# A change to a kernel

A Trainium2 kernel in raw Bass. Each change is traced through the code before it is run; then its result is given, and at the end why.

## The inputs

From the reference program:

~~~python
D_MODEL = 1024
BATCH = 1
SEQ = 512
DEPTH = 2
DEC_BATCH = 8
DEC_SEQ = 8
PAST_LEN = 2048
PAGE_SIZE = 128
N_MIXERS = 2
N_ATTN_LAYERS = (DEPTH + 1) // 2
N_GLA_LAYERS = DEPTH // 2
EPS = 1e-6
WINDOW = 128
HEAD_DIM = 64
N_HEADS = D_MODEL // HEAD_DIM
N_KV_HEADS = 4
GROUP = N_HEADS // N_KV_HEADS
Q_DIM = N_HEADS * HEAD_DIM
KV_DIM = N_KV_HEADS * HEAD_DIM
GLA_HEADS = 4
GLA_DK = D_MODEL // 2
GLA_DV = D_MODEL
GLA_DK_HEAD = GLA_DK // GLA_HEADS
GLA_DV_HEAD = GLA_DV // GLA_HEADS
GLA_GATE_RANK = 16
GLA_GATE_NORMALIZER = 16.0
GLA_CHUNK = 64
GLA_IN_DIM = 2 * GLA_DK + 2 * GLA_DV + GLA_GATE_RANK
D_FF = -(-(8 * D_MODEL) // (3 * 256)) * 256
kernel_name = 'swa_gla_hybrid_decode_step'
_drawn_inputs = setup_inputs
def setup_inputs(seed: int = 0) -> dict:
    key = jax.random.key(seed)
    ks = jax.random.split(key, 18)
    f32 = jnp.float32
    nrm = lambda k, shape, scale: jax.random.normal(k, shape, f32) * scale
    return {
        'x_prompt': nrm(ks[0], (BATCH, SEQ, D_MODEL), 1.0),
        'x_sample': nrm(ks[1], (DEC_BATCH, DEC_SEQ, D_MODEL), 1.0),
        'cache_k': nrm(ks[2], (N_ATTN_LAYERS, DEC_BATCH, WINDOW, N_KV_HEADS, HEAD_DIM), 1.0),
        'cache_v': nrm(ks[3], (N_ATTN_LAYERS, DEC_BATCH, WINDOW, N_KV_HEADS, HEAD_DIM), 1.0),
        'state_gla': nrm(ks[4], (N_GLA_LAYERS, DEC_BATCH, GLA_HEADS, GLA_DK_HEAD, GLA_DV_HEAD), 1.0),
        'norm_mix': 1.0 + nrm(ks[5], (DEPTH, D_MODEL), 0.05),
        'norm_ffn': 1.0 + nrm(ks[6], (DEPTH, D_MODEL), 0.05),
        'norm_final': 1.0 + nrm(ks[7], (D_MODEL,), 0.05),
        'w_attn_in': nrm(ks[8], (N_ATTN_LAYERS, D_MODEL, Q_DIM + 2 * KV_DIM), D_MODEL ** -0.5),
        'w_attn_out': nrm(ks[9], (N_ATTN_LAYERS, Q_DIM, D_MODEL), Q_DIM ** -0.5),
        'attn_sinks': nrm(ks[10], (N_ATTN_LAYERS, N_HEADS), 0.5),
        'w_gla_in': nrm(ks[11], (N_GLA_LAYERS, D_MODEL, GLA_IN_DIM), D_MODEL ** -0.5),
        'w_gla_gate_up': nrm(ks[12], (N_GLA_LAYERS, GLA_GATE_RANK, GLA_DK), GLA_GATE_RANK ** -0.5),
        'b_gla_gate': nrm(ks[13], (N_GLA_LAYERS, GLA_DK), 0.1),
        'gla_out_norm': 1.0 + nrm(ks[14], (N_GLA_LAYERS, GLA_DV_HEAD), 0.05),
        'w_gla_out': nrm(ks[15], (N_GLA_LAYERS, GLA_DV, D_MODEL), GLA_DV ** -0.5),
        'w_ffn_in': nrm(ks[16], (DEPTH, D_MODEL, 2 * D_FF), D_MODEL ** -0.5),
        'w_ffn_out': nrm(ks[17], (DEPTH, D_FF, D_MODEL), D_FF ** -0.5),
    }
def setup_inputs(seed=0):
    import zlib
    import numpy as np
    out = dict(_drawn_inputs(seed))
    spreads = {}
    factors = {}
    for name, (base, spread) in spreads.items():
        noise = np.random.default_rng([zlib.crc32(name.encode()), seed]).standard_normal(out[name].shape)
        drawn = base * np.exp(spread * noise) if base else spread * noise
        out[name] = __import__('jax').numpy.asarray(drawn.astype(out[name].dtype))
    for name, factor in factors.items():
        out[name] = (out[name] * factor).astype(out[name].dtype)
    return out
~~~

## The kernel

This version passes the check below. Parts that the changes do not touch are left out, as marked.

~~~python
from contextlib import ExitStack
import numpy as np
import concourse.bass as bass
from concourse import mybir
F32 = mybir.dt.float32
FR = mybir.dt.float32r
BF16 = mybir.dt.bfloat16
U8 = mybir.dt.uint8
WIDTH = {F32: 4, FR: 4, BF16: 2, U8: 1}
ALU = mybir.AluOpType
ACT = mybir.ActivationFunctionType
P = 128
D = 1024
KC = D // P
NP_TOK = 512
NB, NT = 8, 8
NS_TOK = NB * NT
N = NP_TOK + NS_TOK
H = N // 2
NQB = NP_TOK // P
TT = NQB + 1
WIN = 128
HD = 64
NKV, GRP = 4, 4
CTX = WIN + NT
GH, DK, DV = 4, 128, 256
CH = 64
NCH = NP_TOK // CH
FF = 2816
FC = FF // P
RANK = 16
EPS = 1e-6
NEG = -1.0e30
SLOPES = np.exp2(-8.0 * np.arange(1, NKV * GRP + 1, dtype=np.float32) / np.float32(NKV * GRP)).astype(np.float32)
B_V0, B_K, B_Q, B_O0 = 0, 2, 4, 12
B_F1 = [20, 121]
B_F2 = [64, 165]
B_VG, B_GATE, B_VG2, B_HEAD, B_O1 = 88, 92, 93, 97, 113
NBLK = 189
YS = 320
HI_PARTS = [(0, B_F1[0] + 2, True), (B_F1[0] + 2, B_F2[0] + 24, False),
            (B_F2[0] + 24, B_F1[1] + 2, True), (B_F1[1] + 2, NBLK, False)]
STAGE = 4
RING = 2
N_CONST, N_ATTC, N_GLAC = 11, 4, 4
class Tally:
    def __init__(self, sem, keys):
        self.sem = sem
        self.value = {k: i + 1 for i, k in enumerate(keys)}
        self.seen = 0
    def __getitem__(self, key):
        return self.value[key]
    def one(self, *key):
        self.seen += 1
        key = key[0] if len(key) == 1 else key
        assert self.value[key] == self.seen, (key, self.value[key], self.seen)
        return 1
class Chain:
    def __init__(self, eng, sem):
        self.eng, self.sem, self.n = eng, sem, 0
    def link(self, ins):
        self.n += 1
        ins.then_inc(self.sem, 1)
        self.eng.wait_ge(self.sem, self.n)
def tiles_in_order():
    out = [("K", 0), ("K", 1)] + [("Q", n) for n in range(8)] + [("gate", 0), ("q", 0), ("k", 0)]
    for h in range(GH):
        out += head_blocks(h)
    return out
def head_blocks(h):
    return [[("q", 1), ("k", 1), ("r", 0), ("r", 1)], [("q", 2), ("k", 2), ("r", 2), ("r", 3)],
            [("q", 3), ("k", 3), ("r", 4), ("r", 5)], [("r", 6), ("r", 7)]][h]
def gla_tensor_events():
    out = [("z", 0)]
    for h in range(GH):
        out += [("z", h + 1)] if h + 1 < GH else []
        out += [(w, h - 1) for w in ("y0", "y1", "ys")] if h else []
        out += [(w, h) for w in ("at", "ats", "ke", "kes", "u0", "u1", "u2", "u3", "o0", "o1", "os",
                                 "v0", "v1", "v2", "v3")]
    return out + [(w, GH - 1) for w in ("y0", "y1", "ys")]
def gla_vector_events():
    out = [(w, 0) for w in ("z", "la", "scan", "d1", "d2", "q1", "k1", "k2", "q2")]
    for h in range(GH):
        n = h + 1 < GH
        out += ([("yt", h - 1), ("lo", h - 1)] if h else []) + ([("z", h + 1)] if n else [])
        out += [(w, h) for w in ("at", "ats", "qm", "km")] + ([("la", h + 1), ("scan", h + 1)] if n else [])
        out += [("sa", h), ("sb", h)] + ([(w, h + 1) for w in ("d1", "d2", "q1", "k1", "k2")] if n else [])
        out += [(w, h) for w in ("v", "rs", "on")] + ([("q2", h + 1)] if n else [])
    return out + [("yt", GH - 1), ("lo", GH - 1)]
def gla_scalar_events():
    out = [(w, 0) for w in ("abs", "exp", "ln", "e1", "e2", "ek", "dec", "e3")]
    for h in range(GH):
        n = h + 1 < GH
        out += ([("hi", h - 1)] if h else []) + ([(w, h + 1) for w in ("abs", "exp", "ln")] if n else [])
        out += [("ke", h)] + ([(w, h + 1) for w in ("e1", "e2", "ek", "dec")] if n else [])
        out += [(w, h) for w in ("og", "sq", "rt")] + ([("e3", h + 1)] if n else [])
    return out + [("hi", GH - 1)]
def raw(ap):
    return ap.bitcast(F32)
def build(nc, io):
    with ExitStack() as es:
        def sem(name):
            return es.enter_context(nc.semaphore(name))
        arena = es.enter_context(nc.sbuf_tensor("arena", [P, 212800], U8))
        here = [16512]
        def at(name, off, shape, dt=F32):
            return nc.alloc_sbuf_tensor_at(name, shape, dt, offset=off)
        def take(nbytes):
            off = here[0]
            here[0] += (nbytes + 31) // 32 * 32
            return off
        def sb(name, shape, dt=F32):
            return at(name, take(int(np.prod(shape[1:])) * WIDTH[dt]), shape, dt)
        x = sb("x", [P, KC, N])
        xhi = sb("xhi", [P, KC, N], FR)
        xlo = sb("xlo", [P, KC, N], FR)
        wst = sb("wst", [P, STAGE, 1024])
        whi = sb("whi", [P, RING, 1024], FR)
        wlo = sb("wlo", [P, RING, 1024], FR)
# ... lines 120 to 123 left out
        ident = sb("ident", [P, P])
        mean1 = sb("mean1", [P, P])
        gains = sb("gains", [P, 5, KC])
# ... lines 127 to 129 left out
        epsc, zero = epsz[:, 0:1], epsz[:, 1:2]
        sinkp = sb("sinkp", [P, 8, 2])
# ... lines 132 to 153 left out
        QT = at("QT", r1, [P, 8, N])
        KT = at("KT", r1 + 18432, [P, 2, N])
        V = at("V", r1 + 23040, [P, TT, 256])
        OS = at("OS", r1 + 28160, [P, 2, 256])
# ... lines 158 to 163 left out
        SC = at("SC", tail + 8192, [P, 2, 2, 260])
        silr = at("silr", hhi_at, [P, KC, N])
        QK = at("QK", hlo_at, [P, KC, N])
        VG = at("VG", r1, [P, TT, D])
# ... lines 168 to 175 left out
        AT = at("AT", r2 + 9216, [P, TT, P])
        S = at("S", r2 + 11776, [P, NCH, DV])
        qm = at("qm", r2 + 19968, [P, NB, NB, NT])
        km = at("km", r2 + 22016, [NS_TOK, NB, P])
        og = at("og", r2 + 26112, [P, TT, DV])
        rz = at("rz", tail, [P, N])
        S0 = at("S0", tail + 2304, [P, NB, DV])
        cm = at("cm", tail + 10496, [P, 4 * P], U8)
        cms = at("cms", tail + 11008, [NS_TOK, NS_TOK], U8)
        eye8 = at("eye8", tail + 11072, [P, NB, NB])
        scanm = at("scanm", tail + 11328, [P, N], BF16)
        QS = sq
        gd = sq
        junk = acc
        ps = es.enter_context(nc.psum_tensor("ps", [P, 8, 512], F32))
        s_x = [sem("x_loaded0"), sem("x_loaded1")]
        s_const = sem("constants_loaded")
        s_attc = sem("attention_tables_loaded")
        s_glac = sem("gla_tables_loaded")
        s_out = sem("outputs_stored")
        arrived = [sem(f"weights_arrived{i}") for i in range(STAGE)]
        zeroed = sem("zero_written")
        hi_split = sem("weights_hi_split")
        act_split = sem("weights_hi_split_by_scalar")
        w_split = sem("weights_split")
        w_used = sem("blocks_done")
        x_new, sq_done, hi_done = sem("x_updated"), sem("squares_done"), sem("x_hi_done")
        acc_done, lo_done = sem("squares_added"), sem("x_lo_done")
# ... lines 204 to 220 left out
        ga = Tally(sem("gla_scalar"), gla_scalar_events())
        v_read = Tally(sem("v_tiles_read"), [(part, t) for part in range(3) for t in range(TT)])
        block = es.enter_context(nc.Block())
        def pair(b):
            return ps[:, b:b + 2, 0:H]
        def cols(t, c):
            return t[:, c, :].rearrange("p (a n) -> p a n", a=2)
        def halves(t):
            return t[:, :].rearrange("p (a n) -> p a n", a=2)
        @block.sync
        def _(sp):
            w = io["w_blocks"]
            for n in range(STAGE):
                sp.dma_start(wst[:, n, :], w[n]).then_inc(arrived[n], 16)
            def load(n, slot):
                sp.wait_ge(w_split, n - (STAGE - 1))
                sp.dma_start(wst[:, slot, :], w[n]).then_inc(arrived[slot], 16)
            with sp.Fori(1, NBLK // STAGE) as r:
                for slot in range(STAGE):
                    load(r * STAGE + slot, slot)
            for n in range(NBLK // STAGE * STAGE, NBLK):
                load(n, n % STAGE)
            for c in range(KC):
                sp.wait_ge(y_done, c + 1)
                sp.dma_start(io["y"][:, c, :], x[:, c, :]).then_inc(s_y, 16)
            sp.wait_ge(s_y, 16 * KC)
        @block.gpsimd
        def _(pool):
            def split(n, slot, laps, first, own, k):
                if own:
                    pool.wait_ge(arrived[slot], 16 * laps)
                    if not first:
                        pool.wait_ge(w_used, n - (RING - 1))
                    nc.gpsimd.tensor_tensor(whi[:, slot % RING, :], wst[:, slot, :], zero[:, :].broadcast_to([P, 1024]),
                                            ALU.add).then_inc(hi_split, 1)
                pool.wait_ge(hi_split if own else act_split, k)
                nc.gpsimd.tensor_tensor(wlo[:, slot % RING, :], wst[:, slot, :], raw(whi[:, slot % RING, :]),
                                        ALU.subtract).then_inc(w_split, 1)
            nc.gpsimd.memset(zero[:, :], 0.0).then_inc(zeroed, 1)
            pool.wait_ge(zeroed, 1)
            done = {True: 0, False: 0}
            for n0, n1, own in HI_PARTS:
                k0 = done[own] + 1
                laps = (n1 - n0) // STAGE
                head = range(n0, n0 + STAGE) if n0 == 0 else ()
                for n in head:
                    split(n, n % STAGE, 1, n < RING, own, k0 + n - n0)
                m0 = n0 + len(head)
                laps = (n1 - m0) // STAGE
                with pool.Fori(0, laps) as r:
                    for j in range(STAGE):
                        n = m0 + j
                        split(r * STAGE + n, n % STAGE, r + (n // STAGE + 1), False, own, r * STAGE + (k0 + n - n0))
                for n in range(m0 + laps * STAGE, n1):
                    split(n, n % STAGE, n // STAGE + 1, False, own, k0 + n - n0)
                done[own] += n1 - n0
        @block.tensor
        def _(pe):
            mm = nc.tensor.matmul
            def three(out, stat, mov, start, stop):
                mm(out, stat[0], mov[0], start=start, stop=False)
                mm(out, stat[0], mov[1], start=False, stop=False)
                return mm(out, stat[1], mov[0], start=False, stop=stop)
            def feature_block(b, slot, src, c0, nch, first, last, fresh=None, part=None):
                lo, hi = part or (0, nch)
                for c in range(lo, hi):
                    if fresh is not None:
                        pe.wait_ge(lo_done, KC * fresh + c + 1)
                    w = slice(c * P, (c + 1) * P)
                    for a in range(2):
                        s = slice(a * H, (a + 1) * H)
                        ins = three(ps[:, b + a, 0:H], (whi[:, slot, w], wlo[:, slot, w]),
                                    (src[0][:, c0 + c, s], src[1][:, c0 + c, s]),
                                    first and c == 0, last and c == nch - 1)
                return ins
            xs, hs = (xhi, xlo), (hhi, hlo)
            def tile(n, b, src, before=None):
                pe.wait_ge(w_split, n + 1)
                if before is not None:
                    pe.wait_ge(tile_read.sem, tile_read[before])
                feature_block(b, n % RING, src, 0, KC, True, True).then_inc(w_used, 1)
            def norm_sums(k, b, columns):
                pe.wait_ge(acc_done, KC * (k + 1))
                for a in range(2):
                    ins = mm(ps[:, b + a, 0:H], mean1[:, :], acc[:, a * H:(a + 1) * H], start=True, stop=True)
                if columns:
                    for t in range(TT):
                        m = min(P, N - t * P)
                        ins = mm(ps[0:m, 2, 2 * t:2 * t + 2], acc[:, t * P:t * P + m], mean1[:, 0:2],
                                 start=True, stop=True)
                ins.then_inc(norm_mm, 1)
            def v_blocks(n0, nblk, width, fresh=None):
                per = KC // nblk
                for i in range(nblk):
                    n = n0 + i
                    pe.wait_ge(w_split, n + 1)
                    for c in range(per):
                        k = i * per + c
                        if fresh is not None:
                            pe.wait_ge(lo_done, KC * fresh + k + 1)
                        w = slice(c * width, (c + 1) * width)
                        for t in range(TT):
# ... lines 323 to 327 left out
            v_blocks(B_V0, 2, 256, fresh=0)
            pe.wait_ge(s_const, 16 * N_CONST)
            norm_sums(0, 0, True)
            pe.wait_ge(std_done, 1)
# ... lines 332 to 401 left out
            def turn_out(s):
                par = s % 2
                pe.wait_ge(os_done, s - 31)
                if s >= 34:
                    pe.wait_ge(o_lo, 8 + s - 33)
                for t in range(2):
                    ins = mm(ps[:, par, t * P:(t + 1) * P], OS[:, par, t * P:(t + 1) * P], ident[:, :],
                             start=True, stop=True, is_transpose=True)
                ins.then_inc(ot_done, 1)
            for s in range(43):
                n, i = divmod(s, NQB)
                if n + 1 < 8:
                    blk = B_Q + n + 1
                    if i == 0:
                        pe.wait_ge(w_split, blk + 1)
                        pe.wait_ge(tile_read.sem, tile_read["Q", n])
                    ins = feature_block(0, blk % RING, xs, 0, KC, True, True, part=(2 * i, 2 * i + 2))
# ... lines 419 to 476 left out
            def gate_pre(h):
                if h == 0:
                    pe.wait_ge(s_glac, 16 * N_GLAC)
                else:
                    pe.wait_ge(gv.sem, gv["on", h - 2] if h > 1 else gv["z", 0])
                for a in range(2):
                    ins = mm(ps[:, 4 + a, 0:H], wup[:, h, :], gd[0:RANK, a * H:(a + 1) * H], start=True, stop=True)
                ins.then_inc(gp.sem, gp.one("z", h))
# ... lines 485 to 502 left out
            def state_updates(h):
                pe.wait_ge(ga.sem, ga["ke", h])
                pe.wait_ge(gv.sem, gv["ats", h])
                for u, (b, c) in enumerate(((6, 0), (7, 1), (4, 4), (5, 5))):
                    for i in range(2):
                        r = slice(CH * (c % 2), CH * (c % 2) + CH)
                        ins = mm(ps[:, b, i * DV:(i + 1) * DV], ke[r, (c + 2 * i) // 2, :],
                                 VG[r, (c + 2 * i) // 2, h * DV:(h + 1) * DV], start=True, stop=True)
                    ins.then_inc(gp.sem, gp.one(f"u{u}", h))
# ... lines 512 to 533 left out
            def sequence_updates(h):
                pe.wait_ge(gv.sem, gv["km", h])
                for i, b in enumerate((5, 6, 7, 4)):
                    if i == 1:
                        pe.wait_ge(ga.sem, ga["og", h])
                    for e in range(2):
                        ins = mm(ps[:, b, e * DV:(e + 1) * DV], km[:, 2 * i + e, :],
                                 VG[0:NS_TOK, NQB, h * DV:(h + 1) * DV], start=True, stop=True)
                    ins.then_inc(gp.sem, gp.one(f"v{i}", h))
            def turn_outputs(h):
                pe.wait_ge(gv.sem, gv["on", h])
                for d in range(2):
                    for t in range(NQB):
                        ins = mm(ps[:, 6 + d, t * P:(t + 1) * P], og[:, t, d * P:(d + 1) * P], ident[:, :],
                                 start=True, stop=True, is_transpose=True)
                    ins.then_inc(gp.sem, gp.one(f"y{d}", h))
                for d in range(2):
                    ins = mm(ps[:, 5, YS + d * NS_TOK:YS + (d + 1) * NS_TOK], og[0:NS_TOK, NQB, d * P:(d + 1) * P],
                             ident[0:NS_TOK, 0:NS_TOK], start=True, stop=True, is_transpose=True)
                ins.then_inc(gp.sem, gp.one("ys", h))
# ... lines 554 to 557 left out
            def project_out(m, c0, c1):
                if c0 == 0:
                    pe.wait_ge(w_split, B_O1 + m + 1)
                    pe.wait_ge(tile_read.sem, tile_read[last_in[2 * m]])
                pe.wait_ge(gv.sem, gv["lo", (c1 - 1) // 2])
                ins = feature_block(2 * m, (B_O1 + m) % RING, hs, 0, KC, True, True, part=(c0, c1))
                if c1 == KC:
                    ins.then_inc(w_used, 1)
# ... lines 566 to 596 left out
            norm_sums(4, 4, False)
        @block.vector
        def _(dve):
            chain = Chain(dve, v_chain)
            tt, ts, stt = nc.vector.tensor_tensor, nc.vector.tensor_scalar, nc.vector.scalar_tensor_tensor
            def at_chunk(m):
                return m if isinstance(m, int) else bass.ds(m, 1)
            def chunk(t, m):
                return t[:, m, :] if isinstance(m, int) else t[:, bass.ds(m, 1), :]
            def gain(k, m):
                return gains[:, k, m:m + 1] if isinstance(m, int) else gains[:, k, bass.ds(m, 1)]
            def prepare(k, m, first=False):
                dve.wait_ge(sq_done, m + (KC * k + 1))
                if first:
                    if k:
                        dve.wait_ge(norm_mm, k)
                    nc.vector.tensor_copy(acc[:, :], sq[:, :]).then_inc(acc_done, 1)
                else:
                    dve.wait_ge(acc_done, m + KC * k)
                    tt(acc[:, :], acc[:, :], sq[:, :], ALU.add).then_inc(acc_done, 1)
                if k < 4:
                    dve.wait_ge(hi_done, m + (KC * k + 1))
                    stt(chunk(xlo, m), chunk(x, m), gain(k, m), raw(chunk(xhi, m)), ALU.mult,
                        ALU.subtract).then_inc(lo_done, 1)
            def inv_rms(k, columns):
                dve.wait_ge(std_done, k + 1)
                ins = nc.vector.reciprocal(rbc[:, :], std[:, :])
                if columns:
                    nc.vector.reciprocal(rcol[:, 0:NQB], scol[:, 0:NQB])
                    ins = nc.vector.reciprocal(rcol[0:NS_TOK, NQB:TT], scol[0:NS_TOK, NQB:TT])
                ins.then_inc(rbc_done, 1)
                dve.wait_ge(rbc_done, k + 1)
            def read_values(part, last_block, dst, c0, width):
                dve.wait_ge(w_used, last_block + 1)
                for t in range(TT):
                    m = min(P, N - t * P)
                    ts(dst[0:m, t, c0:c0 + width], ps[0:m, 3 + t, 0:width], rcol[0:m, t:t + 1], None,
                       ALU.mult).then_inc(v_read.sem, v_read.one(part, t))
            def read_tile(key, n, b, dst, scale=None):
                dve.wait_ge(w_used, n + 1)
                ins = (tt(dst, pair(b), halves(rbc), ALU.mult) if scale is None else
                       stt(dst, pair(b), scale, halves(rbc), ALU.mult, ALU.mult))
                ins.then_inc(tile_read.sem, tile_read.one(*key))
            for i in range(2):
                dve.wait_ge(s_x[i], 16)
            dve.wait_ge(s_const, 16 * N_CONST)
            for m in range(KC):
                prepare(0, m, m == 0)
            inv_rms(0, True)
            read_values(0, B_V0 + 1, V, 0, 256)
            for t in range(2):
                read_tile(("K", t), B_K + t, 2 * t, cols(KT, t))
            dve.wait_ge(s_attc, 16 * N_ATTC)
            dve.wait_ge(tile_read.sem, tile_read["K", 1])
            nc.vector.tensor_copy(ktx[:, :, :, WIN:CTX],
                                  KT[:, :, NP_TOK:N].rearrange("p t (b k) -> p t b k", b=NB)).then_inc(s_ktx, 1)
            read_tile(("Q", 0), B_Q, 0, cols(QT, 0), HD ** -0.5)
            def biased(s):
                par = s % 2
                if s >= 2:
                    dve.wait_ge(pt_done, s - 1)
                if s < 32:
# ... lines 659 to 666 left out
                    chain.link(ins)
                    ts(nm[:, par, :], mx[:, par, :], -1.0, None, ALU.mult).then_inc(sm_done, 1)
                else:
                    e = s % 2
                    nc.vector.tensor_copy(SC[:, par, 0, CTX:CTX + 1], sinks[:, e:e + 1])
                    dve.wait_ge(sc_done, s + 1)
                    chain.link(nc.vector.tensor_tensor_reduce(
                        SC[:, par, 0, 0:CTX], ps[:, 3 + 2 * par, 0:CTX], sbias[:, e, :],
                        1.0, sinks[:, e:e + 1], ALU.add, ALU.max, mx[:, par, 0:1]))
                    ts(nm[:, par, 0:1], mx[:, par, 0:1], -1.0, None, ALU.mult).then_inc(sm_done, 1)
            def probs(s):
                par = s % 2
# ... lines 679 to 685 left out
                else:
                    chain.link(nc.vector.reciprocal(rd[:, par, 0:1], dn[:, par, 0:1]))
                    chain.link(ts(SC[:, par, 0, 0:CTX], SC[:, par, 0, 0:CTX], rd[:, par, 0:1], None, ALU.mult))
                    tt(pn[:, par, :, :], SC[:, par, 0, WIN:CTX].unsqueeze(1).to_broadcast([P, NB, NT]),
                       bm[:, (s - 32) // 2, :].unsqueeze(2).to_broadcast([P, NB, NT]), ALU.mult).then_inc(pr_done, 1)
            def sample_views(s, t):
                e, pb = s % 2, (s - 32) // 2
                q = slice(HD * e, HD * e + HD)
                src = ps[q, s % 2, t * P:(t + 1) * P].rearrange("p (b g j k) -> p g b j k", b=2, g=2, j=GRP)[:, t]
                tok = slice(NP_TOK + 2 * NT * pb, NP_TOK + 2 * NT * (pb + 1))
                return src, [o[q, GRP * t:GRP * (t + 1), tok].rearrange("p j (b k) -> p b j k", b=2)
                             for o in (hhi, hlo)]
            for s in range(43):
# ... lines 699 to 713 left out
                if s >= 5 and (s - 5) % NQB == 0 and (s - 5) // NQB < 8:
                    n = (s - 5) // NQB
                    dve.wait_ge(o_hi, n + 1)
                    tt(hlo[:, n, 0:NP_TOK], ps[:, 2, :], raw(hhi[:, n, 0:NP_TOK]), ALU.subtract).then_inc(o_lo, 1)
                if s >= 34 and s < 42:
                    dve.wait_ge(pv_done, s - 1)
                    if s >= 36:
                        dve.wait_ge(ot_done, s - 35)
                    nc.vector.tensor_copy(OS[:, s % 2, :], ps[:, 2, 0:256]).then_inc(os_done, 1)
                if s >= 35:
                    dve.wait_ge(o_hi, 8 + s - 34)
# ... lines 725 to 728 left out
            def add_projection(b0, k, m):
                dve.wait_ge(w_used, b0 + m + 1)
                tt(cols(x, m), pair(2 * (m % 2)), cols(x, m), ALU.add).then_inc(x_new, 1)
                prepare(k, m, m == 0)
            for m in range(KC):
                add_projection(B_O0, 1, m)
            def ffn(l):
                k = 2 * l + 1
                inv_rms(k, False)
                def hidden(f, first):
                    dve.wait_ge(w_used, f * 2 + (B_F1[l] + 1))
                    if not first:
                        dve.wait_ge(silu_done[l], f)
                    tt(halves(gs), pair(0), halves(rbc), ALU.mult).then_inc(g_read[l], 1)
                    dve.wait_ge(w_used, f * 2 + (B_F1[l] + 2))
                    dve.wait_ge(silu_done[l], f + 1)
                    tt(halves(h32), pair(2), halves(sg), ALU.mult).then_inc(u_read[l], 1)
                    dve.wait_ge(h_hi[l], f + 1)
                    tt(chunk(hlo, f), h32[:, :], raw(chunk(hhi, f)), ALU.subtract).then_inc(h_lo[l], 1)
                hidden(0, True)
                with dve.Fori(1, FC) as f:
                    hidden(f, False)
                def down(m, odd, first):
                    dve.wait_ge(w_used, m * 3 + (B_F2[l] + 3))
                    tt(halves(gs), pair(2 * odd), halves(rbc), ALU.mult).then_inc(d_mul[l], 1)
                    dve.wait_ge(d_mul[l], m + 1)
                    tt(chunk(x, m), gs[:, :], chunk(x, m), ALU.add).then_inc(x_new, 1)
                    prepare(k + 1, m, first and not odd)
                for m in range(2):
# ... lines 758 to 766 left out
            tt(gd[0:RANK, :].rearrange("p (a n) -> p a n", a=2), ps[0:RANK, 0:2, 0:H],
               rbc[0:RANK, :].rearrange("p (a n) -> p a n", a=2),
               ALU.mult).then_inc(tile_read.sem, tile_read.one("gate", 0))
            read_values(2, B_HEAD - 1, VG, 512, 512)
            dve.wait_ge(s_glac, 16 * N_GLAC)
            nc.vector.tensor_copy(cm[:, :], q1[:, 0:NQB * P])
            nc.vector.tensor_copy(cms[:, :], k1[0:NS_TOK, 0:NS_TOK])
            chain.link(nc.vector.tensor_copy(scanm[:, :], q2[:, :]))
            def prompt_view(t):
                return t[:, 0:NP_TOK].rearrange("p (c k) -> p c k", k=CH)
            def sample_view(t):
                return t[:, NP_TOK:N].rearrange("p (c k) -> p c k", k=NT)
            def sig(ins, key, h):
                ins.then_inc(gv.sem, gv.one(key, h))
            def gates(h):
                dve.wait_ge(gp.sem, gp["z", h])
                if h >= 2:
                    dve.wait_ge(gv.sem, gv["lo", h - 2])
                ts(halves(t1), pair(4), bgate[:, h:h + 1], None, ALU.add).then_inc(gv.sem, gv.one("z", h))
            def decay(h):
                dve.wait_ge(ga.sem, ga["ln", h])
                stt(t1[:, :], t1[:, :], 0.0, t2[:, :], ALU.min, ALU.subtract).then_inc(gv.sem, gv.one("la", h))
                dve.wait_ge(gv.sem, gv["la", h])
                nc.vector.tensor_tensor_scan(bb[:, h % 2, :], scanm[:, :], t1[:, :], 0.0, ALU.mult,
                                             ALU.add).then_inc(gv.sem, gv.one("scan", h))
            def decayed(h):
# ... lines 793 to 801 left out
                dve.wait_ge(ga.sem, ga["e1", h])
                tt(q1[:, :], q1[:, :], QK[:, 2 * h, :], ALU.mult).then_inc(gv.sem, gv.one("q1", h))
                dve.wait_ge(ga.sem, ga["e2", h])
                tt(k1[:, :], k1[:, :], QK[:, 2 * h + 1, :], ALU.mult).then_inc(gv.sem, gv.one("k1", h))
                dve.wait_ge(ga.sem, ga["ek", h])
                tt(k2[:, :], k2[:, :], QK[:, 2 * h + 1, :], ALU.mult).then_inc(gv.sem, gv.one("k2", h))
            def carried(h):
                dve.wait_ge(ga.sem, ga["e3", h])
                tt(q2[:, :], q2[:, :], QK[:, 2 * h, :], ALU.mult).then_inc(gv.sem, gv.one("q2", h))
            def read_block(key, n, b):
                kind, i = key
                if kind == "q":
                    read_tile(key, n, b, cols(QK, 2 * i), DK ** -0.5)
                elif kind == "k":
                    read_tile(key, n, b, cols(QK, 2 * i + 1))
                else:
                    if i:
                        dve.wait_ge(silr_done, i)
                    read_tile(key, n, b, halves(rz))
# ... lines 821 to 839 left out
            def masked_scores(h):
                if h:
                    dve.wait_ge(gp.sem, gp["os", h - 1])
                dve.wait_ge(gp.sem, gp["at", h])
                sig(nc.vector.copy_predicated(AT[:, 0:NQB, :], cm[:, :].rearrange("p (t k) -> p t k", k=P),
                                              ps[:, 6, :].rearrange("p (t k) -> p t k", k=P)), "at", h)
                dve.wait_ge(gp.sem, gp["ats", h])
                sig(nc.vector.copy_predicated(AT[0:NS_TOK, NQB, 0:NS_TOK], cms[:, :],
                                              ps[0:NS_TOK, 7, 0:NS_TOK]), "ats", h)
            def by_sequence(h):
                dve.wait_ge(gv.sem, gv["q2", h])
                sig(tt(qm[:, :, :, :], sample_view(q2).unsqueeze(1).to_broadcast([P, NB, NB, NT]),
                       eye8[:, :, :].unsqueeze(3).to_broadcast([P, NB, NB, NT]), ALU.mult), "qm", h)
                if h:
                    dve.wait_ge(gp.sem, gp["v3", h - 1])
                dve.wait_ge(ga.sem, ga["ke", h])
                sig(tt(km[:, :, :], ke[0:NS_TOK, NQB, :].unsqueeze(1).to_broadcast([NS_TOK, NB, P]),
                       km1[:, :].unsqueeze(2).to_broadcast([NS_TOK, NB, P]), ALU.mult), "km", h)
# ... lines 858 to 876 left out
            def sequence_states(h):
                dve.wait_ge(gp.sem, gp["v3", h])
                for b in range(NB):
                    ins = stt(S0[:, b, :], S0[:, b, :], dcol[:, h % 2, 8 + b:9 + b],
                              ps[:, (5, 6, 7, 4)[b // 2], (b % 2) * DV:(b % 2 + 1) * DV], ALU.mult, ALU.add)
                sig(ins, "v", h)
            def normed(h):
                dve.wait_ge(ga.sem, ga["rt", h])
                nc.vector.reciprocal(ss[:, 1, 0:NQB], ss[:, 1, 0:NQB])
                sig(nc.vector.reciprocal(ss[0:NS_TOK, 1, NQB:TT], ss[0:NS_TOK, 1, NQB:TT]), "rs", h)
                dve.wait_ge(gv.sem, gv["rs", h])
                for t in range(TT):
                    m = P if t < NQB else NS_TOK
                    ins = ts(og[0:m, t, :], og[0:m, t, :], ss[0:m, 1, t:t + 1], None, ALU.mult)
                sig(ins, "on", h)
# ... lines 892 to 923 left out
            for m in range(KC):
                stt(x[:, m, :], x[:, m, :], gains[:, 4, m:m + 1], rbc[:, :], ALU.mult, ALU.mult).then_inc(y_done, 1)
        @block.scalar
        def _(act):
            chain = Chain(act, a_chain)
            fn = nc.scalar.activation
            def chunk(t, m):
                return t[:, m, :] if isinstance(m, int) else t[:, bass.ds(m, 1), :]
            def gain(k, m):
                return gains[:, k, m:m + 1] if isinstance(m, int) else gains[:, k, bass.ds(m, 1)]
            def prepare(k, m, first=False):
                if k:
                    act.wait_ge(x_new, m + (KC * (k - 1) + 1))
                if k or not first:
                    act.wait_ge(acc_done, m + KC * k)
                fn(sq[:, :] if isinstance(m, int) else sq[:, :].unsqueeze(1), chunk(x, m),
                   ACT.Square).then_inc(sq_done, 1)
                if k < 4:
                    fn(chunk(xhi, m), chunk(x, m), ACT.Copy, scale=gain(k, m)).then_inc(hi_done, 1)
            def rms(k, b, columns):
                act.wait_ge(norm_mm, k + 1)
                ins = fn(halves(std), pair(b), ACT.Sqrt, bias=epsc[:, :])
                if columns:
                    fn(scol[:, 0:NQB], ps[:, 2, 0:2 * NQB].rearrange("p (t e) -> p t e", e=2)[:, :, 0], ACT.Sqrt,
                       bias=epsc[:, :])
                    ins = fn(scol[0:NS_TOK, NQB:TT], ps[0:NS_TOK, 2, 2 * NQB:2 * NQB + 1], ACT.Sqrt,
                             bias=epsc[0:NS_TOK, :])
                ins.then_inc(std_done, 1)
            for i in range(2):
                c = slice(i * KC // 2, (i + 1) * KC // 2)
                act.dma_start(x[:, c, :], io["x"][:, c, :]).then_inc(s_x[i], 16)
            consts = (("gains", gains), ("epsc", epsc), ("mean1", mean1), ("ident", ident), ("sinkp", sinkp),
                      ("sinks", sinks), ("bm", bm), ("bgate", bgate), ("gnorm", gnorm), ("wup", wup), ("km1", km1))
            for name, t in consts:
                act.dma_start(t[tuple(slice(None) for _ in t.shape)], io[name]).then_inc(s_const, 16)
            assert len(consts) == N_CONST
            for dst, name in ((ktx[:, :, :, 0:WIN], "ktx"), (bias[:, :, :], "bias"), (sbias[:, :, :], "sbias"),
                              (Vc[:, :, :], "vc")):
                act.dma_start(dst, io[name]).then_inc(s_attc, 16)
            act.dma_start(io["k_kept"], io["k_cache"][:, NT:WIN, :]).then_inc(s_out, 16)
            act.dma_start(io["v_kept"], io["v_cache"][:, NT:WIN, :]).then_inc(s_out, 16)
            act.wait_ge(s_const, 16 * N_CONST)
            for m in range(KC):
                if m % (KC // 2) == 0:
                    act.wait_ge(s_x[m // (KC // 2)], 16)
                prepare(0, m, m == 0)
            rms(0, 0, True)
            act.wait_ge(tile_read.sem, tile_read["K", 1])
            act.dma_start(io["k_new"], KT[:, :, NP_TOK - WIN:N]).then_inc(s_out, 16)
            act.dma_start(io["v_new"][0:P, :], V[:, NQB - 1, :]).then_inc(s_out, 16)
            act.dma_start(io["v_new"][P:P + NS_TOK, :], V[0:NS_TOK, NQB, :]).then_inc(s_out, 16)
            def exps(s):
                par = s % 2
                act.wait_ge(sm_done, s + 1)
                if s < 32:
                    c0 = 0 if s % NQB else P
                    for hd in range(2):
                        ins = fn(SC[:, par, hd, c0:257], SC[:, par, hd, c0:257], ACT.Exp, bias=nm[:, par, hd:hd + 1],
                                 accum_out=dn[:, par, hd:hd + 1])
                else:
                    ins = fn(SC[:, par, 0, 0:CTX + 1], SC[:, par, 0, 0:CTX + 1], ACT.Exp, bias=nm[:, par, 0:1],
                             accum_out=dn[:, par, 0:1])
                ins.then_inc(ex_done, 1)
# ... lines 987 to 999 left out
            for s in range(43):
# ... lines 1001 to 1004 left out
                if s >= 5 and (s - 5) % NQB == 0 and (s - 5) // NQB < 8:
                    n = (s - 5) // NQB
                    act.wait_ge(pv_done, NQB * (n + 1))
                    fn(hhi[:, n, 0:NP_TOK], ps[:, 2, :], ACT.Copy).then_inc(o_hi, 1)
                if s >= 35:
                    act.wait_ge(ot_done, s - 34)
# ... lines 1011 to 1020 left out
            def ffn(l):
                k = 2 * l + 1
                rms(k, 4, False)
                def hidden(f, first):
                    act.wait_ge(g_read[l], f + 1)
                    if not first:
                        act.wait_ge(u_read[l], f)
                    fn(sg[:, :], gs[:, :], ACT.Silu).then_inc(silu_done[l], 1)
                    act.wait_ge(u_read[l], f + 1)
                    fn(chunk(hhi, f), h32[:, :] if isinstance(f, int) else h32[:, :].unsqueeze(1),
                       ACT.Copy).then_inc(h_hi[l], 1)
                n0 = B_F1[l] + 2
                def split(j, r=0):
                    n = n0 + j
                    act.wait_ge(arrived[n % STAGE], (r + (n // STAGE + 1)) * 16)
                    act.wait_ge(w_used, r * STAGE + (n - (RING - 1)))
                    fn(whi[:, n % RING, :], wst[:, n % STAGE, :], ACT.Copy).then_inc(act_split, 1)
                for f in range(2):
                    split(2 * f)
# ... lines 1040 to 1053 left out
            for dst, name in ((q1[:, 0:NQB * P], "cm"), (k1[0:NS_TOK, 0:NS_TOK], "cms"), (q2[:, :], "scanm"),
                              (eye8[:, :, :], "eye8")):
                act.dma_start(dst, io[name]).then_inc(s_glac, 16)
            act.dma_start(S0[:, :, :], io["s0"][0]).then_inc(s_s0in, 16)
            rms(2, 0, True)
            def log_term(h):
                act.wait_ge(gv.sem, gv["z", h])
                fn(t2[:, :], t1[:, :], ACT.Abs).then_inc(ga.sem, ga.one("abs", h))
                act.wait_ge(ga.sem, ga["abs", h])
                fn(t2[:, :], t2[:, :], ACT.Exp, scale=-1.0).then_inc(ga.sem, ga.one("exp", h))
                act.wait_ge(ga.sem, ga["exp", h])
                fn(t2[:, :], t2[:, :], ACT.Ln, bias=1.0).then_inc(ga.sem, ga.one("ln", h))
            def decays(h):
                b, g = bb[:, h % 2, :], 1.0 / 16.0
                if h:
                    act.wait_ge(gp.sem, gp["kes", h - 1])
                act.wait_ge(gv.sem, gv["d1", h])
                fn(q1[:, :], t1[:, :], ACT.Exp, scale=g).then_inc(ga.sem, ga.one("e1", h))
                fn(k1[:, :], t1[:, :], ACT.Exp, scale=-g).then_inc(ga.sem, ga.one("e2", h))
                act.wait_ge(gv.sem, gv["d2", h])
                fn(k2[:, :], t2[:, :], ACT.Exp, scale=g).then_inc(ga.sem, ga.one("ek", h))
                fn(dcol[:, h % 2, 0:8], b[:, CH - 1:NP_TOK:CH], ACT.Exp, scale=g)
                fn(dcol[:, h % 2, 8:16], b[:, NP_TOK + NT - 1:N:NT], ACT.Exp, scale=g
                   ).then_inc(ga.sem, ga.one("dec", h))
            def decay_in(h):
                if h:
                    act.wait_ge(gp.sem, gp["o1", h - 1])
                    act.wait_ge(gv.sem, gv["qm", h - 1])
                fn(q2[:, :], bb[:, h % 2, :], ACT.Exp, scale=1.0 / 16.0).then_inc(ga.sem, ga.one("e3", h))
            log_term(0)
            decays(0)
            decay_in(0)
            def output_hi(h):
                act.wait_ge(gv.sem, gv["yt", h])
                for d, y in enumerate((t1, t2)):
                    ins = fn(hhi[:, 2 * h + d, :], y[:, :], ACT.Copy)
                ins.then_inc(ga.sem, ga.one("hi", h))
            def turned_keys(h):
                if h:
                    act.wait_ge(gp.sem, gp["v3", h - 1])
                act.wait_ge(gp.sem, gp["ke", h])
                fn(ke[:, 0:NQB, :], ps[:, 4, :].rearrange("p (t k) -> p t k", k=P), ACT.Copy)
                act.wait_ge(gp.sem, gp["kes", h])
                fn(ke[0:NS_TOK, NQB, :], ps[0:NS_TOK, 5, 0:P], ACT.Copy).then_inc(ga.sem, ga.one("ke", h))
            def outputs(h):
                for o in range(2):
                    act.wait_ge(gp.sem, gp[f"o{o}", h])
                    fn(og[:, 2 * o:2 * o + 2, :], ps[:, 6 + o, :].rearrange("p (t k) -> p t k", k=DV), ACT.Copy)
                act.wait_ge(gp.sem, gp["os", h])
                fn(og[0:NS_TOK, NQB, :], ps[0:NS_TOK, 4, 0:DV], ACT.Copy).then_inc(ga.sem, ga.one("og", h))
                act.wait_ge(ga.sem, ga["og", h])
                for t in range(TT):
# ... lines 1106 to 1112 left out
                fn(ss[0:NS_TOK, 1, NQB:TT], ss[0:NS_TOK, 0, NQB:TT], ACT.Sqrt, scale=1.0 / DV,
                   bias=epsc[0:NS_TOK, :]).then_inc(ga.sem, ga.one("rt", h))
            for h in range(GH):
                ahead = head_blocks(h)
# ... lines 1117 to 1151 left out
def tables():
# ... lines 1153 to 1170 left out
    t["cm"] = np.tile(((s // CH == q // CH) & (s <= q)).astype(f), (1, 4))
# ... lines 1172 to 1178 left out
def tiles_of(w):
    k = w.shape[1] // P
    return w.reshape(w.shape[0] // P, P, k, P).transpose(2, 1, 0, 3)
def weight_blocks(w_attn_in, w_attn_out, w_gla_in, w_gla_out, w_ffn_in, w_ffn_out):
    out = []
    def add(a):
        a = np.ascontiguousarray(a).reshape(a.shape[0], P, -1)
        if a.shape[2] < 1024:
            a = np.concatenate([a, np.zeros((a.shape[0], P, 1024 - a.shape[2]), a.dtype)], 2)
        out.append(a)
    def moving(w, per):
        add(w.reshape(KC // per, per, P, w.shape[1]).transpose(0, 2, 1, 3))
    def ffn(l):
        g, u = tiles_of(w_ffn_in[l][:, :FF]), tiles_of(w_ffn_in[l][:, FF:])
        add(np.stack([g, u], 1).reshape(2 * FC, P, KC * P))
        d = np.concatenate([w_ffn_out[l], np.zeros((2 * P, D), w_ffn_out.dtype)], 0)
        add(d.reshape(3, KC, P, KC, P).transpose(3, 0, 2, 1, 4).reshape(3 * KC, P, KC * P))
# ... lines 1196 to 1212 left out
def by_feature(a):
    a = np.moveaxis(a, -1, 0)
    return np.moveaxis(a.reshape((KC, P) + a.shape[1:]), 0, 1)
def kernel(x_prompt, x_sample, cache_k, cache_v, state_gla, norm_mix, norm_ffn, norm_final,
# ... lines 1217 to 1242 left out
    io = {k: nc.dram_tensor(k + "_in", v.shape, mybir.dt.from_np(v.dtype), kind="ExternalInput").ap()
# ... lines 1244 to 1247 left out
    for k, shape in outs.items():
        io[k] = nc.dram_tensor(k + "_out", shape, F32, kind="ExternalOutput").ap()
# ... lines 1250 to 1255 left out
    def window(kept, new):
        return heads(np.concatenate([kept, new[WIN:].reshape(NB, NT, 256)], 1))
# ... lines 1258 to 1263 left out
~~~

## The check

Each version is built for the chip and then run in the instruction-level simulator with its race detector on. The run must end, and the outputs must be finite and agree with the reference within bounds. A version can fail by a data race, a semaphore race, a deadlock, NaN or inf, wrong values, a read of memory that it has not written, or a refusal by the build. The simulator fills memory that was never written with NaN and refuses most reads of bytes that still belong to an earlier tile.

## Change 1, to the kernel above

~~~diff
--- before.py
+++ after.py
@@ -38,11 +38,11 @@
 B_VG, B_GATE, B_VG2, B_HEAD, B_O1 = 88, 92, 93, 97, 113
 NBLK = 189
 YS = 320
-HI_PARTS = [(0, B_F1[0] + 2, True), (B_F1[0] + 2, B_F2[0] + 24, False),
+HI_PARTS = [(1, B_F1[0] + 2, True), (B_F1[0] + 2, B_F2[0] + 24, False),
             (B_F2[0] + 24, B_F1[1] + 2, True), (B_F1[1] + 2, NBLK, False)]
 STAGE = 4
 RING = 2
-N_CONST, N_ATTC, N_GLAC = 11, 4, 4
+N_CONST, N_ATTC, N_GLAC = 10, 4, 4
 class Tally:
     def __init__(self, sem, keys):
         self.sem = sem
@@ -188,7 +188,8 @@
         gd = sq
         junk = acc
         ps = es.enter_context(nc.psum_tensor("ps", [P, 8, 512], F32))
-        s_x = [sem("x_loaded0"), sem("x_loaded1")]
+        s_x = [sem(f"x_loaded{c}") for c in range(KC)]
+        s_gain = sem("gains_loaded")
         s_const = sem("constants_loaded")
         s_attc = sem("attention_tables_loaded")
         s_glac = sem("gla_tables_loaded")
@@ -230,7 +231,11 @@
         @block.sync
         def _(sp):
             w = io["w_blocks"]
-            for n in range(STAGE):
+            sp.dma_start(wst[:, 0, :], w[0]).then_inc(arrived[0], 16)
+            for n in range(1, STAGE):
+                if n == 2:
+                    for c in range(2, KC):
+                        sp.dma_start(x[:, c, :], io["x"][:, c, :]).then_inc(s_x[c], 16)
                 sp.dma_start(wst[:, n, :], w[n]).then_inc(arrived[n], 16)
             def load(n, slot):
                 sp.wait_ge(w_split, n - (STAGE - 1))
@@ -262,9 +267,11 @@
             for n0, n1, own in HI_PARTS:
                 k0 = done[own] + 1
                 laps = (n1 - n0) // STAGE
-                head = range(n0, n0 + STAGE) if n0 == 0 else ()
+                head = range(n0, n0 + STAGE) if n0 < STAGE else ()
+                if n0 < STAGE:
+                    pool.wait_ge(w_split, n0)
                 for n in head:
-                    split(n, n % STAGE, 1, n < RING, own, k0 + n - n0)
+                    split(n, n % STAGE, n // STAGE + 1, n < RING, own, k0 + n - n0)
                 m0 = n0 + len(head)
                 laps = (n1 - m0) // STAGE
                 with pool.Fori(0, laps) as r:
@@ -606,6 +613,10 @@
             def gain(k, m):
                 return gains[:, k, m:m + 1] if isinstance(m, int) else gains[:, k, bass.ds(m, 1)]
             def prepare(k, m, first=False):
+                if k < 4:
+                    dve.wait_ge(hi_done, m + (KC * k + 1))
+                    stt(chunk(xlo, m), chunk(x, m), gain(k, m), raw(chunk(xhi, m)), ALU.mult,
+                        ALU.subtract).then_inc(lo_done, 1)
                 dve.wait_ge(sq_done, m + (KC * k + 1))
                 if first:
                     if k:
@@ -614,10 +625,6 @@
                 else:
                     dve.wait_ge(acc_done, m + KC * k)
                     tt(acc[:, :], acc[:, :], sq[:, :], ALU.add).then_inc(acc_done, 1)
-                if k < 4:
-                    dve.wait_ge(hi_done, m + (KC * k + 1))
-                    stt(chunk(xlo, m), chunk(x, m), gain(k, m), raw(chunk(xhi, m)), ALU.mult,
-                        ALU.subtract).then_inc(lo_done, 1)
             def inv_rms(k, columns):
                 dve.wait_ge(std_done, k + 1)
                 ins = nc.vector.reciprocal(rbc[:, :], std[:, :])
@@ -637,11 +644,14 @@
                 ins = (tt(dst, pair(b), halves(rbc), ALU.mult) if scale is None else
                        stt(dst, pair(b), scale, halves(rbc), ALU.mult, ALU.mult))
                 ins.then_inc(tile_read.sem, tile_read.one(*key))
-            for i in range(2):
-                dve.wait_ge(s_x[i], 16)
+            dve.wait_ge(arrived[0], 16)
+            chain.link(nc.vector.tensor_copy(whi[:, 0, :], wst[:, 0, :]))
+            tt(wlo[:, 0, :], wst[:, 0, :], raw(whi[:, 0, :]), ALU.subtract).then_inc(w_split, 1)
+            dve.wait_ge(s_gain, 16)
+            for m in range(KC):
+                dve.wait_ge(s_x[m], 16)
+                prepare(0, m, m == 0)
             dve.wait_ge(s_const, 16 * N_CONST)
-            for m in range(KC):
-                prepare(0, m, m == 0)
             inv_rms(0, True)
             read_values(0, B_V0 + 1, V, 0, 256)
             for t in range(2):
@@ -934,12 +944,12 @@
             def prepare(k, m, first=False):
                 if k:
                     act.wait_ge(x_new, m + (KC * (k - 1) + 1))
+                if k < 4:
+                    fn(chunk(xhi, m), chunk(x, m), ACT.Copy, scale=gain(k, m)).then_inc(hi_done, 1)
                 if k or not first:
                     act.wait_ge(acc_done, m + KC * k)
                 fn(sq[:, :] if isinstance(m, int) else sq[:, :].unsqueeze(1), chunk(x, m),
                    ACT.Square).then_inc(sq_done, 1)
-                if k < 4:
-                    fn(chunk(xhi, m), chunk(x, m), ACT.Copy, scale=gain(k, m)).then_inc(hi_done, 1)
             def rms(k, b, columns):
                 act.wait_ge(norm_mm, k + 1)
                 ins = fn(halves(std), pair(b), ACT.Sqrt, bias=epsc[:, :])
@@ -949,10 +959,14 @@
                     ins = fn(scol[0:NS_TOK, NQB:TT], ps[0:NS_TOK, 2, 2 * NQB:2 * NQB + 1], ACT.Sqrt,
                              bias=epsc[0:NS_TOK, :])
                 ins.then_inc(std_done, 1)
-            for i in range(2):
-                c = slice(i * KC // 2, (i + 1) * KC // 2)
-                act.dma_start(x[:, c, :], io["x"][:, c, :]).then_inc(s_x[i], 16)
-            consts = (("gains", gains), ("epsc", epsc), ("mean1", mean1), ("ident", ident), ("sinkp", sinkp),
+            act.dma_start(gains[:, :, :], io["gains"]).then_inc(s_gain, 16)
+            for c in range(2):
+                act.dma_start(x[:, c, :], io["x"][:, c, :]).then_inc(s_x[c], 16)
+            act.wait_ge(s_gain, 16)
+            for m in range(KC):
+                act.wait_ge(s_x[m], 16)
+                prepare(0, m, m == 0)
+            consts = (("epsc", epsc), ("mean1", mean1), ("ident", ident), ("sinkp", sinkp),
                       ("sinks", sinks), ("bm", bm), ("bgate", bgate), ("gnorm", gnorm), ("wup", wup), ("km1", km1))
             for name, t in consts:
                 act.dma_start(t[tuple(slice(None) for _ in t.shape)], io[name]).then_inc(s_const, 16)
@@ -963,10 +977,6 @@
             act.dma_start(io["k_kept"], io["k_cache"][:, NT:WIN, :]).then_inc(s_out, 16)
             act.dma_start(io["v_kept"], io["v_cache"][:, NT:WIN, :]).then_inc(s_out, 16)
             act.wait_ge(s_const, 16 * N_CONST)
-            for m in range(KC):
-                if m % (KC // 2) == 0:
-                    act.wait_ge(s_x[m // (KC // 2)], 16)
-                prepare(0, m, m == 0)
             rms(0, 0, True)
             act.wait_ge(tile_read.sem, tile_read["K", 1])
             act.dma_start(io["k_new"], KT[:, :, NP_TOK - WIN:N]).then_inc(s_out, 16)
~~~

### Trace

1. The diff, hunk by hunk.
 - Constants: the first part of `HI_PARTS` starts at block 1, and `N_CONST` becomes 10.
 - Semaphores: `s_x` becomes eight, and `s_gain` is new.
 - Sync: `w[0]`, `w[1]`, x chunks 2..7, `w[2]`, `w[3]`.
 - Pool: head is `range(1, 5)` after `wait_ge(w_split, 1)`, with lap number `n // STAGE + 1`.
 - Vector `prepare`: the xlo write moves ahead of the acc update.
 - Vector start: it splits block 0 into `whi[:, 0]` and `wlo[:, 0]`, then waits for gains and each chunk.
 - Scalar `prepare`: the xhi write moves ahead of the square.
 - Scalar start: gains and x chunks 0, 1 are loaded, `prepare(0, m)` runs, and then the ten constants are loaded. The old loop is removed.

2. Constants count. The tuple now holds epsc, mean1, ident, sinkp, sinks, bm, bgate, gnorm, wup and km1, which is 10. Ten DMAs at 16 give 160 = `16 * N_CONST`. The assert holds.

3. Who writes x before the first read? Scalar's DMAs write chunks 0 and 1; sync's write 2..7. Each chunk has its own semaphore and one increment of 16. Both readers wait on `s_x[m]` at 16 before `prepare(0, m)`. The Trainium skill's DMA page says that only the full 16 means all data landed, and that sharing a semaphore between transfers in flight is the danger. There is no sharing here, so the loads are covered.

4. Who writes gains? `act.dma_start(gains[:, :, :], ...)` does so with `s_gain`. Scalar waits 16 before the scaled Copy, and vector waits 16 before the `stt`. The final vector use of `gains[:, 4, ...]` follows the same wait. The visible scalar `prepare` uses no epsc; `rms(0, 0, True)` does, and `act.wait_ge(s_const, 16 * N_CONST)` still precedes it.

5. Pool by hand, first part (1, 22, True), with k0 = 1.
 - Head n=1: slot 1, arrived[1] ≥ 16, no `w_used` wait, hi_split 1.
 - n=2: slot 2, ring 0, `w_used` ≥ 1, hi_split 2.
 - n=3: slot 3, ring 1, `w_used` ≥ 2, hi_split 3.
 - n=4: slot 0, `n // STAGE + 1` = 2, so arrived[0] ≥ 32, `w_used` ≥ 3, hi_split 4.

6. The loop has m0 = 5 and laps = 17 // 4 = 4. At r=0, blocks 5..8 use slots 1, 2, 3, 0, arrival laps 2, 2, 2, 3 and hi_split 5..8. At r=2 they are 13..16, with laps 4, 4, 4, 5. At r=3, 17..20, with laps 5, 5, 5, 6. The remainder is n=21: slot 1, lap 6, hi_split 21. `done[True]` is 21. Is the next own part shifted wrongly? Part (88, 123) takes k0 = 22, the next increment of `hi_split`. The missing block 0 is missing from both the counter and the expected value. The non-own parts count `act_split` from 1 as before.

7. `w_split` now has two writers. Can a wait be met by the wrong increment? Vector gives the first one. Pool executes `pool.wait_ge(w_split, 1)` before block 1, so its first increment makes 2. Sync's load of n=4 waits for 1, which only vector can supply; n=5 waits for 2. The tensor engine's wait for block 0 is `w_split` ≥ 1 and for block 1 is ≥ 2. The increments are totally ordered.

8. Block 0 buffers. Vector waits `arrived[0]` ≥ 16, copies to `whi[:, 0]`, and `chain.link` waits on its completion semaphore before the subtract reads it back. The skill's VectorE page warns that the pipeline drain does not protect such a same-engine read; the link's wait does. The subtract carries the `w_split` increment. The second load into `wst[:, 0]` waits for that increment, so neither the bytes nor the second increment of `arrived[0]` can precede vector's use. Pool's block 2 overwrites `whi[:, 0]` and `wlo[:, 0]` only after `w_used` ≥ 1. `v_blocks` is partly left out, but its `pe.wait_ge(w_split, n + 1)` is printed.

9. Operands. Vector reads float32 in SBUF and writes float32r in SBUF. The float32r view is read through `raw`, and both subtract inputs start at partition 0. Does `tensor_copy` round as pool's add does? The Trainium skill does not say in terms of float32r. It says the engine computes in fp32 and converts streams, and the kernel's vector `stt` already writes FR tiles. If bits were passed unrounded, only block 0's low half would vanish, which leaves a small residual doubt about values.

10. New handshake for k=0. Scalar: hi(0), sq(0); then hi(1), wait `acc_done` ≥ 1, sq(1); last hi(7), wait ≥ 7, sq(7). Vector: wait hi 1, xlo 0, wait sq 1, acc to 1; last hi 8, xlo 7, sq 8, acc to 8. Every wait asks for something the other side issues without needing a later step. The single `sq` is rewritten only after acc consumed it.

11. Is there a startup cycle? Constants are issued after scalar's eight prepares. Those need vector's acc, which needs weights block 0, gains and x, and no constant. Pool's block 2 needs `w_used` 1; the tensor engine needs lo_done and block 0, both available. `norm_sums(0, ...)` waits for `s_const` later, when scalar has issued those loads. No cycle forms.

12. Later layers: does the moved `stt` read x that vector just wrote, with nothing ordering it? Formerly `sq_done` supplied that order. Now `dve.wait_ge(hi_done, m + (KC * k + 1))` does, because scalar's hi follows `act.wait_ge(x_new, m + (KC * (k - 1) + 1))`, and that increment belongs to the x write. For k=1, m=0: x_new 1, then hi_done 9, then the read. For k=2, m=7: x_new 16, hi_done 24.

13. Scalar's xhi write loses its preceding `acc_done` wait. Could it overwrite xhi still being read? For k=1, x_new 1 follows `w_used` ≥ 13, after the attention input blocks 0..11, all of which read xhi. Those blocks waited for lo_done, so vector's old xlo reads of xhi also finished. For k=2, x_new follows `w_used` ≥ B_F2[0] + 3 = 67, past the hidden blocks. For k=3, B_O1 + 1 = 114 likewise follows all head blocks. The xlo overwrite sits behind the same chain.

14. Does losing vector's `norm_mm` wait before xlo matter? Those sums read acc and mean1, never xlo; the wait still precedes the acc copy. For k=4 both `if k < 4` bodies are skipped. Parts of `down` are left out, though its printed call keeps the same order around `prepare`.

15. Does something rely on lo_done to mean that acc was updated? `norm_sums` waits on `acc_done` itself. Aliases `QS` and `gd` of `sq` are written in later phases, past the norm sums and `inv_rms`. No order is lost.

16. Weighing: no printed line gives a race, wrong count or cycle. The riskiest new access is vector's block 0 split sharing `w_split` and the ring with pool. `pool.wait_ge(w_split, n0)` and `chain.link` close it. The forecast is a pass, with slight doubt over the float32r copy.

Verdict before the run: it passes the check (chance of passing: 88 in 100).

### Result

The version passed the check.

## Why change 1 passed

A near version failed with a semaphore race:

~~~text
SemaphoreRace: Activation (I-6808) waits for semaphore $100 x_loaded0 >= 16, which can be met by Activation (I-6804) (incremented it to 16) and also by SP (I-124) (incremented it to 64): on hardware the wait may pass after either.
~~~

From that version to this one:

~~~diff
--- before.py
+++ after.py
@@ -189,5 +189,5 @@
         junk = acc
         ps = es.enter_context(nc.psum_tensor("ps", [P, 8, 512], F32))
-        s_x = [sem(f"x_loaded{i}") for i in range(2)]
+        s_x = [sem(f"x_loaded{c}") for c in range(KC)]
         s_gain = sem("gains_loaded")
         s_const = sem("constants_loaded")
@@ -236,5 +236,5 @@
                 if n == 2:
                     for c in range(2, KC):
-                        sp.dma_start(x[:, c, :], io["x"][:, c, :]).then_inc(s_x[c % 2], 16)
+                        sp.dma_start(x[:, c, :], io["x"][:, c, :]).then_inc(s_x[c], 16)
                 sp.dma_start(wst[:, n, :], w[n]).then_inc(arrived[n], 16)
             def load(n, slot):
@@ -650,5 +650,5 @@
             dve.wait_ge(s_gain, 16)
             for m in range(KC):
-                dve.wait_ge(s_x[m % 2], 16 * (m // 2 + 1))
+                dve.wait_ge(s_x[m], 16)
                 prepare(0, m, m == 0)
             dve.wait_ge(s_const, 16 * N_CONST)
@@ -965,5 +965,5 @@
             act.wait_ge(s_gain, 16)
             for m in range(KC):
-                act.wait_ge(s_x[m % 2], 16 * (m // 2 + 1))
+                act.wait_ge(s_x[m], 16)
                 prepare(0, m, m == 0)
             consts = (("epsc", epsc), ("mean1", mean1), ("ident", ident), ("sinkp", sinkp),
~~~

The most fragile place is the start, where x arrives in eight pieces through two queues: `act.dma_start` brings chunks 0 and 1, and sync brings 2 to 7.

In this version `s_x = [sem(f"x_loaded{c}") for c in range(KC)]` gives each chunk its own semaphore. `s_x[m]` therefore gets a single increment of 16, and `wait_ge(s_x[m], 16)` on vector and scalar can be met only by chunk m.

The near version used `s_x[c % 2]`, so `x_loaded0` collected chunks 0, 2, 4 and 6 (16, 32, 48, 64). Its message says that scalar's wait for 16 can be met by scalar's own DMA (to 16) and also by SP (to 64). Nothing orders those transfers. Chunk 2 landing first could release the read of chunk 0. The message gives the checker's objection: two different increments can meet this wait, and on hardware it may pass after either. The DMA page gives the chip's reason: two transfers in flight that share a semaphore can satisfy a wait before the first has landed.

The same rule leaves `w_split` sound with two writers. Pool waits `w_split` ≥ 1 before its first increment, and only vector supplies that 1.

The trace in hindsight. The forecast was right. Step 3 decided it: one semaphore and one increment of 16 per chunk, with the shared-semaphore danger named from the DMA page. Step 7 closed the second shared counter, `w_split`. Recounted: ten constants, pool blocks 5 to 8 with laps 2, 2, 2, 3, block 21 with lap 6, and the waits 13, 67 and 114. The pass settles step 9's doubt about the float32r copy for the simulator only; the chip was not run. Step 8 leaned on the partly omitted `v_blocks` for the `w_used` increments, and step 15 on unprinted writes of `QS`. Step 16 ranked the `w_split` handover riskiest, while the near version's run points to the x loads.

To carry over. When a load is cut into pieces issued from two queues, check that each piece has its own semaphore, or that the wait is for the total of all pieces issued on the shared one, or that each piece the wait does not count is ordered after the wait or after the pieces it counts. Without such an order, a target below that total on a shared semaphore does not say which piece landed.
